# A change to a kernel

A Trainium2 kernel in Tile for eight cores. Each change is traced through the code before it is run; then its result is given, and at the end why.

## The reference

~~~python
import math
import jax, jax.numpy as jnp
from jax import lax
import numpy as np
D_MODEL = 1024
BATCH = 1
SEQ = 2048
DEPTH = 1
CHUNK = 64
HEAD_DIM = 64
ROPE_THETA = 10000.0
EPS = 1e-6
NEG = -1e30
MIX_W = D_MODEL
SWA_WIDTH = MIX_W // 2
SWA_Q_HEADS = SWA_WIDTH // HEAD_DIM
SWA_KV_HEADS = 2
SWA_GROUP = SWA_Q_HEADS // SWA_KV_HEADS
SWA_WINDOW = 128
SWA_WIN_CHUNKS = SWA_WINDOW // CHUNK
DIFF_WIDTH = MIX_W - SWA_WIDTH
DIFF_V_DIM = 2 * HEAD_DIM
DIFF_HEADS = DIFF_WIDTH // DIFF_V_DIM
Q_BLOCK = 128
D_FF = -(-8 * D_MODEL // (3 * 256)) * 256
IN_WIDTHS = [SWA_Q_HEADS * HEAD_DIM, SWA_KV_HEADS * HEAD_DIM, SWA_KV_HEADS * HEAD_DIM,
             DIFF_HEADS * 2 * HEAD_DIM, DIFF_HEADS * 2 * HEAD_DIM, DIFF_HEADS * DIFF_V_DIM]
IN_W = sum(IN_WIDTHS)
IN_SPLITS = [int(v) for v in np.cumsum(IN_WIDTHS)[:-1]]
kernel_name = "hybrid_swa_sink_diff_attn_block"
def rms_norm(x, g):
    xf = x.astype(jnp.float32)
    y = xf * lax.rsqrt(jnp.mean(xf * xf, axis=-1, keepdims=True) + EPS)
    return (y * g.astype(jnp.float32)).astype(x.dtype)
def rope_tables(seq):
    inv = 1.0 / (ROPE_THETA ** (jnp.arange(0, HEAD_DIM, 2, dtype=jnp.float32) / HEAD_DIM))
    pos = jnp.arange(seq, dtype=jnp.float32)
    ang = pos[:, None] * inv[None, :]
    return jnp.cos(ang), jnp.sin(ang)
def apply_rope(t, cos, sin):
    x1, x2 = jnp.split(t.astype(jnp.float32), 2, axis=-1)
    c = cos[None, :, None, :]
    s = sin[None, :, None, :]
    return jnp.concatenate([x1 * c - x2 * s, x2 * c + x1 * s], axis=-1).astype(t.dtype)
def swa_sink_attention(q, k, v, sinks):
    b, s, hq, d = q.shape
    nc = s // CHUNK
    qb = q.reshape(b, nc, CHUNK, SWA_KV_HEADS, SWA_GROUP, d)
    def band(t):
        tc = t.reshape(b, nc, CHUNK, SWA_KV_HEADS, d)
        pad = jnp.pad(tc, ((0, 0), (SWA_WIN_CHUNKS - 1, 0), (0, 0), (0, 0), (0, 0)))
        return jnp.concatenate([pad[:, i:i + nc] for i in range(SWA_WIN_CHUNKS)], axis=2)
    kb, vb = band(k), band(v)
    scores = jnp.einsum('bncugd,bnmud->bnugcm', qb, kb).astype(jnp.float32) * (HEAD_DIM ** -0.5)
    slot_chunk = jnp.arange(SWA_WIN_CHUNKS * CHUNK) // CHUNK
    key_chunk = jnp.arange(nc)[:, None] - (SWA_WIN_CHUNKS - 1) + slot_chunk[None, :]
    valid = key_chunk >= 0
    scores = jnp.where(valid[None, :, None, None, None, :], scores, NEG)
    sink = sinks.astype(jnp.float32).reshape(SWA_KV_HEADS, SWA_GROUP)[None, None, :, :, None, None]
    sink = jnp.broadcast_to(sink, scores.shape[:-1] + (1,))
    p = jax.nn.softmax(jnp.concatenate([scores, sink], axis=-1), axis=-1)[..., :-1]
    out = jnp.einsum('bnugcm,bnmud->bncugd', p.astype(v.dtype), vb)
    return out.reshape(b, s, hq * d)
def diff_attention(q, k, v, lam, subln_g, lambda_init):
    b, s, h2, d = q.shape
    h = h2 // 2
    nqb = s // Q_BLOCK
    qb = q.reshape(b, nqb, Q_BLOCK, h2, d).transpose(1, 0, 3, 2, 4)
    kt = k.transpose(0, 2, 1, 3)
    vt = v.transpose(0, 2, 1, 3)
    key_chunk = jnp.arange(s) // CHUNK
    def block(args):
        qi, idx = args
        q_chunk = (idx * Q_BLOCK + jnp.arange(Q_BLOCK)) // CHUNK
        sc = jnp.einsum('bhqd,bhkd->bhqk', qi, kt).astype(jnp.float32) * (HEAD_DIM ** -0.5)
        mask = key_chunk[None, :] <= q_chunk[:, None]
        sc = jnp.where(mask[None, None], sc, NEG)
        p = jax.nn.softmax(sc, axis=-1).reshape(b, h, 2, Q_BLOCK, s)
        a = p[:, :, 0] - lam * p[:, :, 1]
        return jnp.einsum('bhqk,bhkv->bhqv', a.astype(vt.dtype), vt)
    o = lax.map(block, (qb, jnp.arange(nqb)))
    o = o.transpose(1, 0, 3, 2, 4).reshape(b, s, h, DIFF_V_DIM)
    o = rms_norm(o, subln_g) * (1.0 - lambda_init)
    return o.reshape(b, s, h * DIFF_V_DIM)
def setup_float32(seed: int = 0) -> dict:
    key = jax.random.key(0)
    ks = jax.random.split(key, 16)
    nrm = lambda k, shape, scale: jax.random.normal(k, shape, dtype=jnp.float32) * scale
    gain = lambda k, shape: 1.0 + 0.02 * jax.random.normal(k, shape, dtype=jnp.float32)
    return {
        "x": nrm(ks[0], (BATCH, SEQ, D_MODEL), 1.0),
        "w_in": nrm(ks[1], (DEPTH, D_MODEL, IN_W), D_MODEL ** -0.5),
        "swa_sinks": nrm(ks[2], (DEPTH, SWA_Q_HEADS), 1.0),
        "diff_lambda_q1": nrm(ks[3], (DEPTH, HEAD_DIM), 0.1),
        "diff_lambda_k1": nrm(ks[4], (DEPTH, HEAD_DIM), 0.1),
        "diff_lambda_q2": nrm(ks[5], (DEPTH, HEAD_DIM), 0.1),
        "diff_lambda_k2": nrm(ks[6], (DEPTH, HEAD_DIM), 0.1),
        "diff_subln": gain(ks[7], (DEPTH, DIFF_V_DIM)),
        "w_out": nrm(ks[8], (DEPTH, MIX_W, D_MODEL), MIX_W ** -0.5),
        "norm_mix_pre": gain(ks[9], (DEPTH, D_MODEL)),
        "norm_mix_post": gain(ks[10], (DEPTH, D_MODEL)),
        "norm_ffn_pre": gain(ks[11], (DEPTH, D_MODEL)),
        "norm_ffn_post": gain(ks[12], (DEPTH, D_MODEL)),
        "w_gate": nrm(ks[13], (DEPTH, D_MODEL, D_FF), D_MODEL ** -0.5),
        "w_up": nrm(ks[14], (DEPTH, D_MODEL, D_FF), D_MODEL ** -0.5),
        "w_down": nrm(ks[15], (DEPTH, D_FF, D_MODEL), D_FF ** -0.5),
    }
def reference_float32(x, w_in, swa_sinks, diff_lambda_q1, diff_lambda_k1, diff_lambda_q2, diff_lambda_k2,
              diff_subln, w_out, norm_mix_pre, norm_mix_post, norm_ffn_pre, norm_ffn_post,
              w_gate, w_up, w_down):
    b, s, _ = x.shape
    cos, sin = rope_tables(s)
    for l in range(DEPTH):
        lambda_init = 0.8 - 0.6 * math.exp(-0.3 * l)
        h = rms_norm(x, norm_mix_pre[l])
        proj = h @ w_in[l]
        qa, ka, va, qd, kd, vd = jnp.split(proj, IN_SPLITS, axis=-1)
        qa = apply_rope(qa.reshape(b, s, SWA_Q_HEADS, HEAD_DIM), cos, sin)
        ka = apply_rope(ka.reshape(b, s, SWA_KV_HEADS, HEAD_DIM), cos, sin)
        va = va.reshape(b, s, SWA_KV_HEADS, HEAD_DIM)
        out_a = swa_sink_attention(qa, ka, va, swa_sinks[l])
        qd = apply_rope(qd.reshape(b, s, 2 * DIFF_HEADS, HEAD_DIM), cos, sin)
        kd = apply_rope(kd.reshape(b, s, 2 * DIFF_HEADS, HEAD_DIM), cos, sin)
        vd = vd.reshape(b, s, DIFF_HEADS, DIFF_V_DIM)
        lam = (jnp.exp(jnp.sum(diff_lambda_q1[l].astype(jnp.float32) * diff_lambda_k1[l].astype(jnp.float32)))
               - jnp.exp(jnp.sum(diff_lambda_q2[l].astype(jnp.float32) * diff_lambda_k2[l].astype(jnp.float32)))
               + lambda_init)
        out_b = diff_attention(qd, kd, vd, lam, diff_subln[l], lambda_init)
        mixed = jnp.concatenate([out_a, out_b], axis=-1) @ w_out[l]
        x = x + rms_norm(mixed, norm_mix_post[l])
        h = rms_norm(x, norm_ffn_pre[l])
        f = (jax.nn.silu(h @ w_gate[l]) * (h @ w_up[l])) @ w_down[l]
        x = x + rms_norm(f, norm_ffn_post[l])
    return x
_drawn_inputs = setup_float32
def setup_float32(seed=0):
    import zlib
    import numpy as np
    out = dict(_drawn_inputs(seed))
    spreads = {}
    factors = {'swa_sinks': 8.0,
     'diff_lambda_q2': 8.0,
     'diff_subln': 3.296,
     'norm_mix_post': 3.53,
     'norm_ffn_pre': 3.402,
     'norm_ffn_post': 5.009}
    for name, (base, spread) in spreads.items():
        noise = np.random.default_rng([zlib.crc32(name.encode()), seed]).standard_normal(out[name].shape)
        drawn = base * np.exp(spread * noise) if base else spread * noise
        out[name] = __import__('jax').numpy.asarray(drawn.astype(out[name].dtype))
    for name, factor in factors.items():
        out[name] = (out[name] * factor).astype(out[name].dtype)
    return out
def setup_inputs():
    return {k: jnp.asarray(v).astype(jnp.bfloat16) for k, v in setup_float32(0).items()}
def reference(**inputs):
    out = reference_float32(**{k: v.astype(jnp.float32) for k, v in inputs.items()})
    return jax.tree.map(lambda v: v.astype(jnp.bfloat16), out)
~~~

## The kernel

This version passes the check below. Parts that the changes do not touch are left out, as marked.

~~~python
import math
from contextlib import ExitStack
import numpy as np
import ml_dtypes
import concourse.bass as bass
from concourse import mybir
from concourse.libnrt import PhysicalAddress, get_dma_mask_from_physical, logical_to_physical_core_id
BF = mybir.dt.bfloat16
F32 = mybir.dt.float32
I32 = mybir.dt.int32
AF = mybir.ActivationFunctionType
OP = mybir.AluOpType
AX = mybir.AxisListType
PSUM = bass.MemoryType.PSUM
GROUPS = [list(range(8))]
D = 1024
DFF = 2816
EPS = 1e-6
NEG = -30000.0
BIG = -1.0e30
LOW, HIGH = 1.0e-26, 1.0e26
SCALE = 0.125
LAMBDA_INIT = 0.2
def input_shard_spec():
    return {}
def _tables():
# ... lines 27 to 52 left out
        for tq in range(2):
# ... lines 54 to 58 left out
    edge[0, :, 64] = BIG
    const = np.stack([ident, perm], axis=1)
    bf = ml_dtypes.bfloat16
    return rope.reshape(8, 128, 1024).astype(bf), mask, const.astype(bf), edge
def kernel(tc, ins, outs):
    nc = tc.nc
# ... lines 65 to 69 left out
    w_up = ins["w_up"][0].rearrange("(k p) n -> p k n", p=128)
    w_down = ins["w_down"][0].rearrange("(f p) n -> p f n", p=128)
    rope_np, mask_np, const_np, edge_np = _tables()
    rope_d = nc.inline_tensor(rope_np, name="rope_tab")
# ... lines 74 to 79 left out
    with ExitStack() as st:
        pool = lambda name, bufs=1, **kw: st.enter_context(tc.tile_pool(name=name, bufs=bufs, **kw))
        per = pool("per")
        wpool = pool("w", 11)
        psx = pool("psx", 2, space=PSUM)
        psy = pool("psy", 2, space=PSUM)
        psb = pool("psb", 2, space=PSUM)
        small = pool("small", 4)
        turn = [0]
        def bank(name="ps", which=None):
            if which is None:
                turn[0] ^= 1
                which = turn[0]
            return (psx if which == 0 else psy).tile([128, 512], F32, tag="xy"[which], name=name)
        def wtile(shape):
            return wpool.tile(shape, BF, tag="w", name="wt")
        const = per.tile([128, 2, 128], BF, name="const")
        ident, perm = const[:, 0, :], const[:, 1, :]
        x_own = per.tile([128, 2, D], BF, name="x_own")
        kall = per.tile([128, 8, 1024], BF, name="kall")
        vall = per.tile([128, 8, 2 * 516], BF, name="vall")
        mask = per.tile([128, 2], F32, name="mask")
        gains = per.tile([128, 17], F32, name="gains")
        gpost = per.tile([128, 2, D], BF, name="gpost")
        lam = per.tile([128, 2], F32, name="lam")
        esink = per.tile([128, 4], F32, name="esink")
        sums = per.tile([128, 32], F32, name="sums")
        odT = per.tile([128, 4, 256], BF, name="odT")
        oaT = per.tile([128, 4, 256], BF, name="oaT")
        pnr = pool("pnr", 1)
        st_p1 = ExitStack()
        atp = pool("atp")
        p1 = st_p1.enter_context(tc.tile_pool(name="p1", bufs=1))
        p1r = st_p1.enter_context(tc.tile_pool(name="p1r", bufs=2))
        x_halo = p1.tile([128, 2, D], BF, name="x_halo")
        rope = p1.tile([128, 2, 4, 2, 64], BF, name="rope")
        raw_g = p1.tile([17, 128], BF, name="raw_g")
        hid = (pid_sp + 7) % 8
        for t in range(2):
            for i2 in range(2):
                eng, pid = ((nc.sync, pid_sp), (nc.scalar, pid_act))[i2]
                eng.dma_start(
                    out=x_own[64 * i2:64 * i2 + 64, t, :],
                    in_=x[bass.ds(pid * 64 + (2 * t + i2) * 512, 64), :])
        nc.gpsimd.dma_start(out=const[:], in_=const_d[:, :, :])
        nc.gpsimd.dma_start(out=raw_g[0:8, :], in_=ins["norm_mix_pre"][0].rearrange("(k p) -> k p", p=128))
        nc.gpsimd.dma_start(out=raw_g[8:16, :], in_=ins["norm_ffn_pre"][0].rearrange("(k p) -> k p", p=128))
        nc.gpsimd.dma_start(out=raw_g[16:17, :], in_=ins["diff_subln"][0:1, :])
        nc.gpsimd.dma_start(out=mask[:], in_=mask_d[bass.ds(pid_pl, 1), :, :].rearrange("o p n -> (o p) n"))
        def load_w(tile_ap, src):
            return nc.sync.dma_start(out=tile_ap, in_=src)
        w_kd = wtile([128, 8, 512])
# ... lines 132 to 150 left out
        lamv = p1.tile([128, 4, 64], BF, name="lamv")
        sink = p1.tile([128, 8], BF, name="sink")
# ... lines 153 to 157 left out
        kloc = atp.tile([128, 16, 4, 16], BF, name="kloc")
        vloc = atp.tile([128, 2, 4, 129], BF, name="vloc")
        qbd = atp.tile([128, 4, 2, 256], BF, name="qbd")
        qabd = atp.tile([128, 2, 4, 256], BF, name="qabd")
        kax = atp.tile([128, 4, 2, 64], BF, name="kax")
        va = atp.tile([128, 4, 2, 65], BF, name="va")
        ptd = [atp.tile([128, 4, 4, 128], BF, name=f"ptd{n}") for n in range(2)]
        ones = atp.tile([128, 128], F32, name="ones")
# ... lines 166 to 170 left out
        mhalf = atp.tile([128, 2], F32, name="mhalf")
        nc.vector.memset(mhalf[:], -0.5)
        def rstd_of(ss, n, plus=None):
            w = ss.shape[1]
            ms = small.tile([128, w], F32, tag="ms", name="ms")
            if plus is None:
                nc.vector.tensor_scalar(out=ms[:], in0=ss, scalar1=1.0 / n, scalar2=EPS, op0=OP.mult, op1=OP.add)
            else:
                nc.vector.scalar_tensor_tensor(out=ms[:], in0=ss, scalar=1.0 / n, in1=plus, op0=OP.mult, op1=OP.add)
            y = small.tile([128, w], F32, tag="rs", name="rs")
            nc.gpsimd.tensor_tensor(out=y[:], in0=ms[:], in1=mhalf[:, 0:w], op=OP.pow)
            return y
        def rstd_halves(ss):
            part = small.tile([128, 1], F32, tag="part", name="part")
            nc.vector.tensor_scalar(out=part[:], in0=ss[:, 0:1], scalar1=1.0 / D, scalar2=EPS, op0=OP.mult, op1=OP.add)
            return rstd_of(ss[:, 1:2], D, plus=part[:])
# ... lines 187 to 192 left out
        xo = p1.tile([128, 8, 256], BF, name="xo")
        xT = p1.tile([128, 8, 4, 2, 64], BF, name="xT")
        rs_rows = {}
        def row_scale(xt, key):
            ss = small.tile([128, 2], F32, tag="ssx", name="ssx")
            for t in range(2):
                junk = p1.tile([128, D], BF, tag="junk", name="junk")
                tc.keep_in_program_order(nc.scalar.activation(junk[:], xt[:, t, :], AF.Square, accum_out=ss[:, t:t + 1]))
            r = rstd_of(ss[:], D)
            keep = p1.tile([128, 2], F32, name=f"keep{key}")
            nc.vector.tensor_copy(keep[:], r[:])
            dg = p1.tile([128, 2, 128], F32, name=f"diag{key}")
# ... lines 205 to 207 left out
            return dg
        def scale_rope(dg, which):
            rb = bank("rb")
            for t in range(2):
                nc.tensor.matmul(rb[:, t * 128:(t + 1) * 128], lhsT=ones[:], rhs=dg[:, t, :], start=True, stop=True)
            nc.vector.tensor_tensor(
                out=rope[:, :, :, which, :], in0=rope[:, :, :, which, :],
                in1=rb[:, 0:256].rearrange("p (i r) -> p i r", i=4).unsqueeze(1).to_broadcast([128, 2, 4, 64]), op=OP.mult)
        def transpose_x(xt, t):
            tp = bank("tp")
            tpb = tp[:].bitcast(BF).rearrange("p (k n) -> p k n", k=8)
            for k in range(8):
                nc.tensor.transpose(tpb[:, k, :], xt[:, t, k * 128:(k + 1) * 128], ident)
            return tpb
# ... lines 222 to 234 left out
        def rope_start(ps):
            qb = p1r.tile([128, 512], BF, tag="qb", name="qb")
            nc.scalar.copy(qb[:], ps)
            return qb
        def rope_end(qb, cosv, sinv, dims, write):
            rot = bank("rot")
            nc.tensor.matmul(rot[:], lhsT=perm, rhs=qb[:], start=True, stop=True)
            t1 = p1r.tile([128, 512], BF, tag="t1", name="t1")
            t2 = p1r.tile([128, 512], BF, tag="t2", name="t2")
            v = lambda ap: ap.rearrange(dims[0], **dims[1])
            nc.vector.tensor_tensor(out=v(t1[:]), in0=v(qb[:]), in1=cosv, op=OP.mult)
            nc.vector.tensor_tensor(out=v(t2[:]), in0=v(rot[:]), in1=sinv, op=OP.mult)
            write(t1, t2)
        own_dims = ("p (b i r) -> p b i r", dict(b=2, i=4))
        def proj_T(w, b):
            ps = bank("pq")
            for j in range(2):
                h = 2 * b + j
                for k in range(8):
                    nc.tensor.matmul(ps[:, j * 256:(j + 1) * 256], lhsT=w[:, k, h * 128:(h + 1) * 128],
                                     rhs=xo[:, k, :], start=(k == 0), stop=(k == 7))
            return rope_start(ps[:])
        def wr_kd(b):
            def wr(t1, t2):
                nc.vector.tensor_tensor(out=kloc[:, :, 2 * b:2 * b + 2, :].rearrange("p j h t -> p h t j"),
                                        in0=t1[:].rearrange("p (h t j) -> p h t j", h=2, t=16),
                                        in1=t2[:].rearrange("p (h t j) -> p h t j", h=2, t=16), op=OP.add)
            return wr
        def wr_q(dst, b):
            def wr(t1, t2):
                for e in range(2):
                    sl = slice(64 * e, 64 * e + 64)
                    nc.vector.tensor_tensor(out=dst(b, e),
                                            in0=t1[sl, :].rearrange("p (a n) -> p a n", a=2),
                                            in1=t2[sl, :].rearrange("p (a n) -> p a n", a=2), op=OP.add)
            return wr
# ... lines 271 to 303 left out
        rows_ho = p1.tile([128, 4], F32, name="rows_ho")
# ... lines 305 to 310 left out
        ps = bank("pka")
# ... lines 312 to 316 left out
        def wr_ka(t1, t2):
            nc.vector.tensor_tensor(out=kax[:].rearrange("p i b r -> p (i b r)"), in0=t1[:], in1=t2[:], op=OP.add)
        ps = bank("pva")
# ... lines 320 to 329 left out
        lprod = p1.tile([128, 2, 64], F32, name="lprod")
        es = p1.tile([128, 2, 2, 2], F32, name="es")
# ... lines 332 to 336 left out
        pta = [atp.tile([128, 2, 512], BF, name=f"pta{n}") for n in range(2)]
        for n in range(2):
            sps = psb.tile([128, 2, 512], F32, tag="b", name="sps")
# ... lines 340 to 353 left out
        lsum = p1.tile([128, 2], F32, name="lsum")
# ... lines 355 to 365 left out
        wgu = []
        def load_gu(f):
            wt = wtile([128, 2, 8, 256])
            for n, w in enumerate((w_gate, w_up)):
                ld = load_w(wt[:, n], w[:, :, f * 256:(f + 1) * 256])
                if f < 9:
                    tc.add_manual_dep(ld.ins, sent.ins.name,
                                      mybir.DependencyInfo(mybir.DependencyClass.Sync, mybir.DependencyReason.DATA),
                                      reason="send first")
            wgu.append(wt)
        for f in range(9):
            load_gu(f)
        mid = pool("mid", reuse_waits="tile")
        x1 = mid.tile([128, 2, D], F32, name="x1")
        hT = mid.tile([128, 8, 256], BF, name="hT")
        p2 = pool("p2", reuse_waits="tile")
        p2r = pool("p2r", 2, reuse_waits="tile")
        ptw = [p2.tile([128, 2, 4, 128], BF, name=f"ptw{n}") for n in range(3)]
        kview = kall[:].rearrange("p r (j n) -> p (r j) n", j=16)
        count = {"d": 0, "w": 0}
        def unit_scores(tq, hp, i, qs):
            diag = i == 2 * tq + 1
            w = 64 if diag else 128
            lo = tq * 128 + 128 - w
            sps = psb.tile([128, 1024], F32, tag="b", name="sps")
            for a, q in enumerate(qs):
                for hh in range(2):
                    h = 2 * hp + hh
                    o = (a * 2 + hh) * 2 * w
                    nc.tensor.matmul(sps[:, o:o + 2 * w], lhsT=kview[:, :, h * 16 + i * 4 + q],
                                     rhs=qbd[:, h, :, lo:lo + w], start=True, stop=True)
            if diag:
                pt = ptd[count["d"] % 2]
                count["d"] += 1
                view = pt[:, :, :, 64:128]
                masked = view
            else:
                pt = ptw[count["w"] % 3]
                count["w"] += 1
                view = pt[:]
                masked = pt[:, :, :, 0:64] if i == 2 * tq else None
            nc.scalar.activation(view, sps[:].rearrange("p (a b n) -> p a b n", b=4, n=w), AF.Exp, scale=SCALE)
            if masked is not None:
                nc.vector.tensor_scalar(out=masked, in0=masked, scalar1=3.0e38, scalar2=mask[:, 0:1],
                                        op0=OP.min, op1=OP.mult)
            return pt
        def unit_values(tq, hp, i, qs, pt, acc, first, last):
            for a, q in enumerate(qs):
                for hh in range(2):
                    for m in range(2):
                        nc.tensor.matmul(acc[hh][:, m, 0:129], lhsT=pt[:, a, 2 * hh + m, :],
                                         rhs=vall[:, (i % 2) * 4 + q, :].rearrange(
                                             "p (t h d) -> p t h d", t=2, h=4)[:, i // 2, 2 * hp + hh, :],
                                         start=(first and a == 0 and m == 0), stop=(last and a == len(qs) - 1),
                                         skip_group_check=True)
        units = []
        for tq in range(2):
# ... lines 423 to 426 left out
        def finish_heads(hp, tq, acc):
            od = p2r.tile([128, 2, 128], F32, tag="od", name="od")
            r = small.tile([128, 2, 2], F32, tag="rl", name="rl")
# ... lines 430 to 434 left out
            for hh in range(2):
                a = acc[hh]
                t1 = p2.tile([128, 128], F32, tag="ot", name="ot")
                nc.vector.tensor_scalar(out=t1[:], in0=a[:, 0, 0:128], scalar1=r[:, hh, 0:1], scalar2=None, op0=OP.mult)
                nc.vector.scalar_tensor_tensor(out=od[:, hh, :], in0=a[:, 1, 0:128], scalar=r[:, hh, 1:2], in1=t1[:],
                                               op0=OP.mult, op1=OP.add)
            sq = p2.tile([128, 2, 128], F32, tag="oj", name="oj")
            nc.vector.tensor_tensor(out=sq[:], in0=od[:], in1=od[:], op=OP.mult)
            ss = small.tile([128, 2], F32, tag="ss2", name="ss2")
            nc.vector.tensor_reduce(out=ss[:], in_=sq[:], axis=AX.X, op=OP.add)
            rr = rstd_of(ss[:], 128)
            ob = p2r.tile([128, 2, 128], BF, tag="ob", name="ob")
            for hh in range(2):
                nc.vector.tensor_scalar(out=ob[:, hh, :], in0=od[:, hh, :], scalar1=rr[:, hh:hh + 1], scalar2=None,
                                        op0=OP.mult)
            def evac():
                tp = bank("tpo", 1 - tq)
                tpb = tp[:].bitcast(BF)
                for hh in range(2):
                    nc.tensor.transpose(tpb[:, hh * 128:(hh + 1) * 128], ob[:, hh, :], ident)
                nc.vector.tensor_scalar(
                    out=odT[:, 2 * hp:2 * hp + 2, tq * 128:(tq + 1) * 128],
                    in0=tpb[:, 0:256].rearrange("p (h n) -> p h n", h=2),
                    scalar1=gains[:, 16:17], scalar2=None, op0=OP.mult)
            return evac
        ahead = [unit_scores(*units[n][0]) for n in range(2)]
        oa = p2.tile([128, 4, 2, 2, 64], BF, name="oa")
        def swa_finish(i, ov, es, l):
            nc.vector.tensor_tensor(out=l.rearrange("p (j e) -> p j e", j=2), in0=ov[:, :, :, 64],
                                    in1=es[:].rearrange("p (j e) -> p j e", j=2), op=OP.add)
            rl = small.tile([128, 4], F32, tag="la", name="la")
            nc.vector.reciprocal(rl[:], l)
            nc.vector.tensor_tensor(out=oa[:, i], in0=ov[:, :, :, 0:64],
                                    in1=rl[:].rearrange("p (j e) -> p j e", j=2).unsqueeze(3).to_broadcast([128, 2, 2, 64]),
                                    op=OP.mult)
        def swa_transpose():
            tp = bank("tpa")
            tpb = tp[:].bitcast(BF).rearrange("p (i j n) -> p i j n", i=4, j=2)
            for i in range(4):
                for jp in range(2):
                    nc.tensor.transpose(tpb[:, i, jp, :], oa[:, i, jp].rearrange("p e d -> p (e d)"), ident)
            for jp in range(2):
                nc.vector.tensor_copy(
                    oaT[:, 2 * jp:2 * jp + 2, :].rearrange("p j (i r) -> p j i r", i=4),
                    tpb[:, :, jp, :].rearrange("p i (j r) -> p j i r", j=2))
        for i in range(4):
            ops = bank("ops")
            ov = ops[:, 0:260].rearrange("p (j e d) -> p j e d", j=2, e=2)
            pt = pta[i // 2][:, i % 2, :].rearrange("p (e j r) -> p e j r", e=2, j=4)
            for jp in range(2):
                for e in range(2):
                    nc.tensor.matmul(ov[:, jp, e, :], lhsT=pt[:, e, 2 * jp:2 * jp + 2, :].rearrange("p j r -> p (j r)"),
                                     rhs=va[:, i, e, :], start=(jp == 0 and e == 0), stop=True,
                                     skip_group_check=True)
            swa_finish(i, ov, esink, sums[:, 16 + 4 * i:20 + 4 * i])
        swa_transpose()
        def norm_tail(sts, g, res, dst, after=None):
            ss = small.tile([128, 2], F32, tag="ssn", name="ssn")
            tmp = pnr.tile([128, D], F32, tag="tmpn", name="tmpn")
            junk = pnr.tile([128, 512], BF, tag="junkn", name="junkn")
            for n, ps in enumerate(sts):
                nc.scalar.activation(junk[:], ps, AF.Square, accum_out=ss[:, n:n + 1])
                nc.vector.tensor_tensor(out=tmp[:, n * 512:(n + 1) * 512], in0=ps, in1=g[:, n * 512:(n + 1) * 512], op=OP.mult)
            r = rstd_halves(ss)
            for n in range(2):
                sl = slice(n * 512, (n + 1) * 512)
                nc.vector.scalar_tensor_tensor(out=dst[:, sl], in0=tmp[:, sl], scalar=r[:], in1=res[:, sl],
                                               op0=OP.mult, op1=OP.add)
                if after:
                    after(n)
        def mix_mm(tq):
            sts = []
            for n in range(2):
                ps = bank("mix", 1 - tq)
                for k in range(8):
                    lt = (oaT if k < 4 else odT)[:, k % 4, tq * 128:(tq + 1) * 128]
                    rt = (wo_a if k < 4 else wo_b)[:, k % 4, n * 512:(n + 1) * 512]
                    nc.tensor.matmul(ps[:], lhsT=lt, rhs=rt, start=(k == 0), stop=(k == 7))
                sts.append(ps[:])
            return sts
        def mix_norm(tq, sts):
            ss = small.tile([128, 2], F32, tag="ssh", name="ssh")
            junk = pnr.tile([128, 512], BF, tag="junkn", name="junkn")
            def sq(n):
                nc.scalar.activation(junk[:], x1[:, tq, n * 512:(n + 1) * 512], AF.Square, accum_out=ss[:, n:n + 1])
            norm_tail(sts, gpost[:, 0, :], x_own[:, tq, :], x1[:, tq, :], after=sq)
            r = rstd_halves(ss)
            hs = kloc[:].rearrange("p j h t -> p (j h t)")
            nc.vector.tensor_scalar(out=hs, in0=x1[:, tq, :], scalar1=r[:], scalar2=None, op0=OP.mult)
            return hs
        def h_transpose(tq, hs):
            tp = bank("tph", 0)
            tpb = tp[:].bitcast(BF).rearrange("p (k n) -> p k n", k=8)
            for k in range(8):
                nc.tensor.transpose(tpb[:, k, :], hs[:, k * 128:(k + 1) * 128], ident)
            nc.vector.tensor_tensor(out=hT[:, :, tq * 128:(tq + 1) * 128], in0=tpb,
                                    in1=gains[:, 8:16].unsqueeze(2).to_broadcast([128, 8, 128]), op=OP.mult)
        state = {}
        for n, (u, fst, lst) in enumerate(units):
            tq, hp = u[0], u[1]
            if n + 2 < len(units):
                ahead.append(unit_scores(*units[n + 2][0]))
            if fst:
# ... lines 538 to 549 left out
        h_transpose(0, hs0)
        p3 = pool("p3", reuse_waits="tile")
        p3r = pool("p3r", 2, reuse_waits="tile")
        actT = p3.tile([128, 22, 256], BF, name="actT")
        def gate_up(f, lo, hi, middle=None):
            w = hi - lo
            ps = psb.tile([128, 2, 2, 256], F32, tag="b", name="gu")
            for s in range(2):
                if middle and s == 1:
                    middle()
                for n in range(2):
                    for k in range(8):
                        nc.tensor.matmul(ps[:, s, n, 0:w], lhsT=wgu[f][:, n, k, s * 128:(s + 1) * 128],
                                         rhs=hT[:, k, lo:hi], start=(k == 0), stop=(k == 7))
            gate_act(f, lo, hi, ps)
        def gate_act(f, lo, hi, ps):
            w = hi - lo
            sg = p3r.tile([128, 2, 256], F32, tag="sg", name="sg")
            nc.scalar.activation(sg[:, :, 0:w], ps[:, :, 0, 0:w], AF.Silu)
            nc.vector.tensor_tensor(out=actT[:, 2 * f:2 * f + 2, lo:hi], in0=sg[:, :, 0:w], in1=ps[:, :, 1, 0:w], op=OP.mult)
        EARLY = 6
        okt = small.tile([128, 32], F32, tag="okt", name="okt")
        nc.vector.tensor_scalar(out=okt[:], in0=sums[:], scalar1=LOW, scalar2=None, op0=OP.is_ge)
        nc.vector.scalar_tensor_tensor(out=okt[:], in0=sums[:], scalar=HIGH, in1=okt[:], op0=OP.is_le, op1=OP.mult)
        ok1 = small.tile([128, 1], F32, tag="ok1", name="ok1")
        nc.vector.tensor_reduce(out=ok1[:], in_=okt[:], axis=AX.X, op=OP.min)
        flag = small.tile([1, 1], I32, tag="flag", name="flag")
        def count():
            cnt = bank("cnt", 1)
            nc.tensor.matmul(cnt[0:1, 0:1], lhsT=ok1[:], rhs=ones[:, 0:1], start=True, stop=True)
            nc.vector.tensor_scalar(out=flag[:], in0=cnt[0:1, 0:1], scalar1=127.5, scalar2=None, op0=OP.is_lt)
        gate_up(0, 0, 128, middle=count)
        state[1, 1]()
        bad = nc.values_load(flag[0:1, 0:1], min_val=0, max_val=1)
        def dyn(ap):
            return ap.rearrange("p o n -> p (o n)")
        def safe_swa():
            qt, pn, pT = ptw[0][:, 0, 0, :], ptw[0][:, 0, 1, :], ptw[0][:, 0, 2, :]
            with tc.For_i(0, 4) as i:
                with tc.For_i(0, 2) as e:
                    for jp in range(2):
                        nc.vector.tensor_copy(qt.rearrange("p (j r) -> p j r", j=2),
                                              qabd[:].rearrange("p e j n -> p (e j) n")
                                              [:, bass.ds(4 * e + 2 * jp, 2), bass.ds(64 * i, 64)])
                        sc = bank("sas", 1)
                        nc.tensor.matmul(sc[:, 0:128], lhsT=qt,
                                         rhs=dyn(kax[:].rearrange("p i b r -> p i (b r)")[:, bass.ds(i, 1), :]),
                                         start=True, stop=True)
                        nc.vector.tensor_scalar(out=sc[:, 0:64], in0=sc[:, 0:64], scalar1=edges[:, bass.ds(64 + i, 1)],
                                                scalar2=None, op0=OP.add)
                        mx = small.tile([128, 4], F32, tag="mx", name="mx")
                        rs = rsink[:, bass.ds(e + 2 * jp, 1)]
                        nc.vector.tensor_reduce(out=mx[:, 0:1], in_=sc[:, 0:128], axis=AX.X, op=OP.max)
                        nc.vector.scalar_tensor_tensor(out=mx[:, 0:1], in0=mx[:, 0:1], scalar=SCALE, in1=rs,
                                                       op0=OP.mult, op1=OP.max)
                        nc.vector.tensor_scalar(out=mx[:, 1:2], in0=mx[:, 0:1], scalar1=-1.0, scalar2=None, op0=OP.mult)
                        nc.scalar.activation(pn, sc[:, 0:128], AF.Exp, scale=SCALE, bias=mx[:, 1:2])
                        nc.scalar.activation(mx[:, 2:3], rs, AF.Exp, bias=mx[:, 1:2])
                        tp = bank("tps", 1)
                        tpb = tp[:].bitcast(BF)
                        nc.tensor.transpose(tpb[:, 0:128], pn, ident)
                        nc.vector.tensor_copy(pT, tpb[:, 0:128])
                        ov = bank("opss", 0)
                        nc.tensor.matmul(ov[:, 0:65], lhsT=pT,
                                         rhs=va[:].rearrange("p i e d -> p (i e d)")[:, bass.ds(130 * i + 65 * e, 65)],
                                         start=True, stop=True)
                        nc.vector.tensor_tensor(out=mx[:, 3:4], in0=ov[:, 64:65], in1=mx[:, 2:3], op=OP.add)
                        nc.vector.reciprocal(mx[:, 3:4], mx[:, 3:4])
                        nc.vector.tensor_scalar(
                            out=oa[:].rearrange("p i j e d -> p (i j e d)")[:, bass.ds(256 * i + 64 * e + 128 * jp, 64)],
                            in0=ov[:, 0:64], scalar1=mx[:, 3:4], scalar2=None, op0=OP.mult)
            swa_transpose()
        def safe_diff():
            pn, pT = ptw[0][:, 0], ptw[1][:, 0]
            om = p2.tile([128, 2, 128], F32, tag="oj", name="oj")
            buf = x1[:].rearrange("p a n -> p (a n)")
            zero = ptw[1][:, 1, 0, :]
            nc.vector.memset(zero, 0.0)
            with tc.For_i(0, 4) as h:
                with tc.For_i(0, 2) as tq:
                    with tc.For_i(0, 2) as m:
                        sc = [psb.tile([128, 1024], F32, tag="b", name="scs") for _ in range(2)]
                        mx = small.tile([128, 4], F32, tag="mx", name="mx")
                        for i in range(4):
                            nc.tensor.matmul(
                                sc[i // 2][:, (i % 2) * 512:(i % 2) * 512 + 512],
                                lhsT=qbd[:].rearrange("p h m n -> p (h m n)")[:, bass.ds(512 * h + 256 * m + 128 * tq, 128)],
                                rhs=kall[:].rearrange("p r (j n) -> p (r j) n", j=16)[:, :, bass.ds(16 * h + 4 * i, 4)],
                                start=True, stop=True)
                        for z in range(2):
                            edge = sc[z][:].rearrange("p (i r n) -> p (i r) n", i=2, r=8)
                            nc.vector.tensor_tensor(
                                out=buf[:, 1024 * z:1024 * z + 1024].rearrange("p (i n) -> p i n", n=64), in0=edge,
                                in1=edges[:, bass.ds(32 * tq + 16 * z, 16)].unsqueeze(2).to_broadcast([128, 16, 64]),
                                op=OP.add)
                            nc.vector.tensor_reduce(out=mx[:, z:z + 1], in_=buf[:, 1024 * z:1024 * z + 1024], axis=AX.X, op=OP.max)
                        nc.vector.tensor_tensor(out=mx[:, 0:1], in0=mx[:, 0:1], in1=mx[:, 1:2], op=OP.max)
                        nc.vector.tensor_scalar(out=mx[:, 0:1], in0=mx[:, 0:1], scalar1=-SCALE, scalar2=None, op0=OP.mult)
                        acc = bank("accs", 0)
                        nc.tensor.matmul(acc[:, 0:129], lhsT=zero, rhs=const[:].rearrange("p a b -> p (a b)")[:, 0:129],
                                         start=True, stop=False, skip_group_check=True)
                        with tc.For_i(0, 2) as z:
                            for y in range(2):
                                nc.scalar.activation(
                                    pn.rearrange("p q k -> p k q"),
                                    buf[:, bass.ds(1024 * z + 512 * y, 512)].rearrange("p (k q) -> p k q", q=4),
                                    AF.Exp, scale=SCALE, bias=mx[:, 0:1])
                                tp = bank("tps", 1)
                                tpb = tp[:].bitcast(BF)
                                for q in range(4):
                                    nc.tensor.transpose(tpb[:, q * 128:(q + 1) * 128], pn[:, q, :], ident)
                                nc.vector.tensor_copy(pT.rearrange("p q k -> p (q k)"), tpb[:, 0:512])
                                for q in range(4):
                                    nc.tensor.matmul(acc[:, 0:129], lhsT=pT[:, q, :],
                                                     rhs=vall[:, 4 * y + q, :][:, bass.ds(516 * z + 129 * h, 129)],
                                                     start=False, stop=True, skip_group_check=True)
                        nc.vector.reciprocal(mx[:, 2:3], acc[:, 128:129])
                        nc.vector.tensor_scalar(out=om[:].rearrange("p m d -> p (m d)")[:, bass.ds(128 * m, 128)],
                                                in0=acc[:, 0:128], scalar1=mx[:, 2:3], scalar2=None, op0=OP.mult)
                    nc.vector.scalar_tensor_tensor(out=om[:, 0, :], in0=om[:, 1, :], scalar=lam[:, 1:2], in1=om[:, 0, :],
                                                   op0=OP.mult, op1=OP.add)
                    nc.vector.tensor_tensor(out=om[:, 1, :], in0=om[:, 0, :], in1=om[:, 0, :], op=OP.mult)
                    ss = small.tile([128, 1], F32, tag="sssafe", name="sssafe")
                    nc.vector.tensor_reduce(out=ss[:], in_=om[:, 1, :], axis=AX.X, op=OP.add)
                    rr = rstd_of(ss[:], 128)
                    nc.vector.tensor_scalar(out=pn[:, 0, :], in0=om[:, 0, :], scalar1=rr[:, 0:1], scalar2=None, op0=OP.mult)
                    tp = bank("tpf", 1)
                    tpb = tp[:].bitcast(BF)
                    nc.tensor.transpose(tpb[:, 0:128], pn[:, 0, :], ident)
                    nc.vector.tensor_scalar(out=odT[:].rearrange("p h n -> p (h n)")[:, bass.ds(256 * h + 128 * tq, 128)],
                                            in0=tpb[:, 0:128], scalar1=gains[:, 16:17], scalar2=None, op0=OP.mult)
        edges = p3.tile([128, 68], F32, name="edges")
        rsink = p3.tile([128, 4], F32, name="rsink")
        sink2 = p3.tile([128, 8], BF, name="sink2")
        with tc.If(bad > 0, preferred_fallthrough_block=False):
            nc.gpsimd.dma_start(out=edges[:], in_=edge_d[bass.ds(pid_pl, 1), :, :].rearrange("o p n -> (o p) n"))
            nc.gpsimd.dma_start(out=sink2[:], in_=ins["swa_sinks"][0:1, :].to_broadcast([128, 8]))
            for j2 in range(2):
# ... lines 688 to 690 left out
                                      .rearrange("p e j -> p j e"))
            safe_swa()
            safe_diff()
            h_transpose(0, mix_norm(0, mix_mm(0)))
            ps = psb.tile([128, 2, 2, 256], F32, tag="b", name="gus")
            with tc.For_i(0, 2) as z:
                for n in range(2):
                    for k in range(8):
                        nc.tensor.matmul(dyn(ps[:, bass.ds(z, 1), n, 0:128]), lhsT=wgu[0][:, n, k, bass.ds(128 * z, 128)],
                                         rhs=hT[:, k, 0:128], start=(k == 0), stop=(k == 7))
            gate_act(0, 0, 128, ps)
        load_gu(9)
        load_gu(10)
        wd = []
        for f in range(6):
            nf = 4 if f < 5 else 2
            wt = wtile([128, nf, 1024])
            load_w(wt[:], w_down[:, 4 * f:4 * f + nf, :])
            wd.append(wt)
        hs1 = mix_norm(1, mix_mm(1))
        for f in range(1, EARLY):
            gate_up(f, 0, 128)
        h_transpose(1, hs1)
        for f in range(EARLY):
            gate_up(f, 128, 256)
        for f in range(EARLY, 11):
            gate_up(f, 0, 256)
        def to_rank0(cc, pieces):
            for arm in tc.SwitchCoreId([mybir.EngineType.Pool]):
                rank = arm.logical % 8
                if rank == 0:
                    cc.wait_entry_barrier(synchronizes=[])
                phys = logical_to_physical_core_id(arm.logical - rank, arm.node_id_4)
                dst = PhysicalAddress.from_phys(phys, node_id=arm.node_id_4)
                for sem, recv, src in pieces:
                    if rank == 0:
                        cc.wait_inc(cc.sems[sem], 80, acquire=[recv[:, 1:8]])
                    else:
                        cc.remote_dma(recv[:, rank], src, remote_sem=cc.sems[sem], pid=dst.pnc, routing_id=dst.rid,
                                      dma_engine_mask=get_dma_mask_from_physical(int(arm) % 128, phys))
        ov = out.rearrange("(i n r) d -> i r n d", n=8, r=64)
        obs = [ptw[tq][:].rearrange("p a b n -> p (a b n)") for tq in range(2)]
        with tc.collective(replica_groups=GROUPS, shared_outs=[kall[:], vall[:]], sems=3) as cc:
            for tq in range(2):
                sts = []
                for n in range(2):
                    ps = bank("dn", tq)
                    for f in range(22):
                        nc.tensor.matmul(ps[:], lhsT=actT[:, f, tq * 128:(tq + 1) * 128],
                                         rhs=wd[f // 4][:, f % 4, n * 512:(n + 1) * 512], start=(f == 0), stop=(f == 21))
                    sts.append(ps[:])
                ob = obs[tq]
                norm_tail(sts, gpost[:, 1, :], x1[:, tq, :], ob)
                if tq == 0:
                    to_rank0(cc, [(0, kall[:], ob)])
                else:
                    to_rank0(cc, [(1 + n, vall[:, :, n * 512:(n + 1) * 512], ob[:, n * 512:(n + 1) * 512])
                                  for n in range(2)])
                cols = [slice(0, 1024)] if tq == 0 else [slice(0, 512), slice(512, 1024)]
                for m, cs in enumerate(cols):
                    whole = kall if tq == 0 else vall
                    for i2 in range(2):
                        nc.scalar.dma_start(out=ov[2 * tq + i2, :, 0, cs], in_=ob[64 * i2:64 * i2 + 64, cs])
                    for i2 in range(2):
                        nc.sync.dma_start(out=ov[2 * tq + i2, :, 1:8, cs], in_=whole[64 * i2:64 * i2 + 64, 1:8, cs])
~~~

## The check

Each version is built for the chip and then run in the instruction-level simulator with its race detector on. The run must end, and the outputs must be finite and agree with the reference within bounds. A version can fail by a data race, a semaphore race, a deadlock, NaN or inf, wrong values, a read of memory that it has not written, or a refusal by the build. The simulator fills memory that was never written with NaN and refuses most reads of bytes that still belong to an earlier tile. Tile gives a tile its slot at its first write; tiles of one tag take their slots in the order in which the code first writes them, while other ready work may be reordered; a deadlock over slots is found when the kernel is built.

## Change 1, to the kernel above

~~~diff
--- before.py
+++ after.py
@@ -80,7 +80,9 @@
     with ExitStack() as st:
         pool = lambda name, bufs=1, **kw: st.enter_context(tc.tile_pool(name=name, bufs=bufs, **kw))
         per = pool("per")
-        wpool = pool("w", 11)
+        wpool = pool("w")
+        slots = [wpool.tile([128, 4096], BF, name=f"w{n}") for n in range(11)]
+        turn_w = [0]
         psx = pool("psx", 2, space=PSUM)
         psy = pool("psy", 2, space=PSUM)
         psb = pool("psb", 2, space=PSUM)
@@ -92,7 +94,12 @@
                 which = turn[0]
             return (psx if which == 0 else psy).tile([128, 512], F32, tag="xy"[which], name=name)
         def wtile(shape):
-            return wpool.tile(shape, BF, tag="w", name="wt")
+            size = int(np.prod(shape[1:]))
+            names = "abcd"[:len(shape) - 1]
+            flat = slots[turn_w[0] % len(slots)][:, 0:size]
+            turn_w[0] += 1
+            return flat.rearrange(f"p ({' '.join(names)}) -> p {' '.join(names)}",
+                                  **dict(zip(names, shape[1:])))
         const = per.tile([128, 2, 128], BF, name="const")
         ident, perm = const[:, 0, :], const[:, 1, :]
         x_own = per.tile([128, 2, D], BF, name="x_own")
@@ -456,6 +463,7 @@
                     out=odT[:, 2 * hp:2 * hp + 2, tq * 128:(tq + 1) * 128],
                     in0=tpb[:, 0:256].rearrange("p (h n) -> p h n", h=2),
                     scalar1=gains[:, 16:17], scalar2=None, op0=OP.mult)
+            evac.ob = ob
             return evac
         ahead = [unit_scores(*units[n][0]) for n in range(2)]
         oa = p2.tile([128, 4, 2, 2, 64], BF, name="oa")
@@ -468,7 +476,7 @@
                                     in1=rl[:].rearrange("p (j e) -> p j e", j=2).unsqueeze(3).to_broadcast([128, 2, 2, 64]),
                                     op=OP.mult)
         def swa_transpose():
-            tp = bank("tpa")
+            tp = bank("tpa", 0)
             tpb = tp[:].bitcast(BF).rearrange("p (i j n) -> p i j n", i=4, j=2)
             for i in range(4):
                 for jp in range(2):
@@ -502,10 +510,10 @@
                                                op0=OP.mult, op1=OP.add)
                 if after:
                     after(n)
-        def mix_mm(tq):
+        def mix_mm(tq, which=None):
             sts = []
             for n in range(2):
-                ps = bank("mix", 1 - tq)
+                ps = bank("mix", 1 - tq if which is None else which)
                 for k in range(8):
                     lt = (oaT if k < 4 else odT)[:, k % 4, tq * 128:(tq + 1) * 128]
                     rt = (wo_a if k < 4 else wo_b)[:, k % 4, n * 512:(n + 1) * 512]
@@ -579,7 +587,6 @@
             nc.tensor.matmul(cnt[0:1, 0:1], lhsT=ok1[:], rhs=ones[:, 0:1], start=True, stop=True)
             nc.vector.tensor_scalar(out=flag[:], in0=cnt[0:1, 0:1], scalar1=127.5, scalar2=None, op0=OP.is_lt)
         gate_up(0, 0, 128, middle=count)
-        state[1, 1]()
         bad = nc.values_load(flag[0:1, 0:1], min_val=0, max_val=1)
         def dyn(ap):
             return ap.rearrange("p o n -> p (o n)")
@@ -591,7 +598,7 @@
                         nc.vector.tensor_copy(qt.rearrange("p (j r) -> p j r", j=2),
                                               qabd[:].rearrange("p e j n -> p (e j) n")
                                               [:, bass.ds(4 * e + 2 * jp, 2), bass.ds(64 * i, 64)])
-                        sc = bank("sas", 1)
+                        sc = psb.tile([128, 1024], F32, tag="b", name="sas")
                         nc.tensor.matmul(sc[:, 0:128], lhsT=qt,
                                          rhs=dyn(kax[:].rearrange("p i b r -> p i (b r)")[:, bass.ds(i, 1), :]),
                                          start=True, stop=True)
@@ -605,7 +612,7 @@
                         nc.vector.tensor_scalar(out=mx[:, 1:2], in0=mx[:, 0:1], scalar1=-1.0, scalar2=None, op0=OP.mult)
                         nc.scalar.activation(pn, sc[:, 0:128], AF.Exp, scale=SCALE, bias=mx[:, 1:2])
                         nc.scalar.activation(mx[:, 2:3], rs, AF.Exp, bias=mx[:, 1:2])
-                        tp = bank("tps", 1)
+                        tp = psb.tile([128, 1024], F32, tag="b", name="tps")
                         tpb = tp[:].bitcast(BF)
                         nc.tensor.transpose(tpb[:, 0:128], pn, ident)
                         nc.vector.tensor_copy(pT, tpb[:, 0:128])
@@ -654,7 +661,7 @@
                                     pn.rearrange("p q k -> p k q"),
                                     buf[:, bass.ds(1024 * z + 512 * y, 512)].rearrange("p (k q) -> p k q", q=4),
                                     AF.Exp, scale=SCALE, bias=mx[:, 0:1])
-                                tp = bank("tps", 1)
+                                tp = psb.tile([128, 1024], F32, tag="b", name="tps")
                                 tpb = tp[:].bitcast(BF)
                                 for q in range(4):
                                     nc.tensor.transpose(tpb[:, q * 128:(q + 1) * 128], pn[:, q, :], ident)
@@ -673,7 +680,7 @@
                     nc.vector.tensor_reduce(out=ss[:], in_=om[:, 1, :], axis=AX.X, op=OP.add)
                     rr = rstd_of(ss[:], 128)
                     nc.vector.tensor_scalar(out=pn[:, 0, :], in0=om[:, 0, :], scalar1=rr[:, 0:1], scalar2=None, op0=OP.mult)
-                    tp = bank("tpf", 1)
+                    tp = psb.tile([128, 1024], F32, tag="b", name="tpf")
                     tpb = tp[:].bitcast(BF)
                     nc.tensor.transpose(tpb[:, 0:128], pn[:, 0, :], ident)
                     nc.vector.tensor_scalar(out=odT[:].rearrange("p h n -> p (h n)")[:, bass.ds(256 * h + 128 * tq, 128)],
@@ -681,7 +688,46 @@
         edges = p3.tile([128, 68], F32, name="edges")
         rsink = p3.tile([128, 4], F32, name="rsink")
         sink2 = p3.tile([128, 8], BF, name="sink2")
-        with tc.If(bad > 0, preferred_fallthrough_block=False):
+        def load_rest():
+            load_gu(9)
+            load_gu(10)
+            wd = []
+            for f in range(6):
+                nf = 4 if f < 5 else 2
+                wt = wtile([128, nf, 1024])
+                load_w(wt[:], w_down[:, 4 * f:4 * f + nf, :])
+                wd.append(wt)
+            return wd
+        def down(tq, sts, wd):
+            for n in range(2):
+                for f in range(22):
+                    nc.tensor.matmul(sts[n], lhsT=actT[:, f, tq * 128:(tq + 1) * 128],
+                                     rhs=wd[f // 4][:, f % 4, n * 512:(n + 1) * 512], start=(f == 0), stop=(f == 21))
+        obs = [ptw[tq][:].rearrange("p a b n -> p (a b n)") for tq in range(2)]
+        dn1 = [bank("dn1", 1)[:] for n in range(2)]
+        def finish_down(wd):
+            dn0 = [bank("dn0", 0)[:] for n in range(2)]
+            down(0, dn0, wd)
+            norm_tail(dn0, gpost[:, 1, :], x1[:, 0, :], obs[0])
+            down(1, dn1, wd)
+        EARLY = 6
+        kept = turn_w[0]
+        with tc.If(bad == 0, preferred_fallthrough_block=True) as choice:
+            gate_up(1, 0, 128)
+            state[1, 1]()
+            hs1 = mix_norm(1, mix_mm(1))
+            wd = load_rest()
+            for f in range(2, EARLY):
+                gate_up(f, 0, 128)
+            h_transpose(1, hs1)
+            for f in range(EARLY):
+                gate_up(f, 128, 256)
+            for f in range(EARLY, 11):
+                gate_up(f, 0, 256)
+            finish_down(wd)
+        del wgu[9:]
+        turn_w[0] = kept
+        with choice.Else():
             nc.gpsimd.dma_start(out=edges[:], in_=edge_d[bass.ds(pid_pl, 1), :, :].rearrange("o p n -> (o p) n"))
             nc.gpsimd.dma_start(out=sink2[:], in_=ins["swa_sinks"][0:1, :].to_broadcast([128, 8]))
             for j2 in range(2):
@@ -691,30 +737,12 @@
                                       .rearrange("p e j -> p j e"))
             safe_swa()
             safe_diff()
-            h_transpose(0, mix_norm(0, mix_mm(0)))
-            ps = psb.tile([128, 2, 2, 256], F32, tag="b", name="gus")
-            with tc.For_i(0, 2) as z:
-                for n in range(2):
-                    for k in range(8):
-                        nc.tensor.matmul(dyn(ps[:, bass.ds(z, 1), n, 0:128]), lhsT=wgu[0][:, n, k, bass.ds(128 * z, 128)],
-                                         rhs=hT[:, k, 0:128], start=(k == 0), stop=(k == 7))
-            gate_act(0, 0, 128, ps)
-        load_gu(9)
-        load_gu(10)
-        wd = []
-        for f in range(6):
-            nf = 4 if f < 5 else 2
-            wt = wtile([128, nf, 1024])
-            load_w(wt[:], w_down[:, 4 * f:4 * f + nf, :])
-            wd.append(wt)
-        hs1 = mix_norm(1, mix_mm(1))
-        for f in range(1, EARLY):
-            gate_up(f, 0, 128)
-        h_transpose(1, hs1)
-        for f in range(EARLY):
-            gate_up(f, 128, 256)
-        for f in range(EARLY, 11):
-            gate_up(f, 0, 256)
+            wd = load_rest()
+            for tq in range(2):
+                h_transpose(tq, mix_norm(tq, mix_mm(tq, 0)))
+            for f in range(11):
+                gate_up(f, 0, 256)
+            finish_down(wd)
         def to_rank0(cc, pieces):
             for arm in tc.SwitchCoreId([mybir.EngineType.Pool]):
                 rank = arm.logical % 8
@@ -729,21 +757,13 @@
                         cc.remote_dma(recv[:, rank], src, remote_sem=cc.sems[sem], pid=dst.pnc, routing_id=dst.rid,
                                       dma_engine_mask=get_dma_mask_from_physical(int(arm) % 128, phys))
         ov = out.rearrange("(i n r) d -> i r n d", n=8, r=64)
-        obs = [ptw[tq][:].rearrange("p a b n -> p (a b n)") for tq in range(2)]
         with tc.collective(replica_groups=GROUPS, shared_outs=[kall[:], vall[:]], sems=3) as cc:
             for tq in range(2):
-                sts = []
-                for n in range(2):
-                    ps = bank("dn", tq)
-                    for f in range(22):
-                        nc.tensor.matmul(ps[:], lhsT=actT[:, f, tq * 128:(tq + 1) * 128],
-                                         rhs=wd[f // 4][:, f % 4, n * 512:(n + 1) * 512], start=(f == 0), stop=(f == 21))
-                    sts.append(ps[:])
                 ob = obs[tq]
-                norm_tail(sts, gpost[:, 1, :], x1[:, tq, :], ob)
                 if tq == 0:
                     to_rank0(cc, [(0, kall[:], ob)])
                 else:
+                    norm_tail(dn1, gpost[:, 1, :], x1[:, tq, :], ob)
                     to_rank0(cc, [(1 + n, vall[:, :, n * 512:(n + 1) * 512], ob[:, n * 512:(n + 1) * 512])
                                   for n in range(2)])
                 cols = [slice(0, 1024)] if tq == 0 else [slice(0, 512), slice(512, 1024)]
~~~

### Trace

1. The hunks, in diff order.
   - `wpool`: one tag with 11 bufs becomes 11 named tiles `slots[n]` of [128, 4096] BF, plus a counter `turn_w`.
   - `wtile`: returns a rearranged view of `slots[turn_w % 11]` instead of a new tile.
   - `evac.ob = ob`: an attribute only.
   - `swa_transpose`: its bank is fixed to x (0).
   - `mix_mm`: gains an optional `which`.
   - `state[1, 1]()`: moves from before `values_load` into the fast branch.
   - `safe_swa`, `safe_diff`: `sas`, `tps`, `tpf` move from tag y to psb tag b.
   - New `load_rest`, `down`, `finish_down`; `obs` moves up; `dn1` takes two y tiles.
   - The If is inverted: the fast branch holds the FFN, and `choice.Else()` holds the safe path with its own FFN. `del wgu[9:]` and `turn_w[0] = kept` stand between them.
   - Collective: the down matmuls leave it; only the `norm_tail` for tq 1 stays.

2. Are the shapes and space of `wtile` sound? `wtile([128, 2, 8, 256])` gives 2*8*256 = 4096 elements, the full slot; `[128, 8, 512]` gives 4096; `[128, 4, 1024]` gives 4096 and `[128, 2, 1024]` gives 2048. The names "abc" or "ab" cover the free dims, and all sizes are supplied to the rearrange. Eleven slots of 8 KiB are 88 KiB per partition, the same as 11 bufs of that size. Indexing such as `wt[:, n]` and `wgu[f][:, n, k, ...]` works on a view. Nothing is refused here.

3. What did the old tag provide that the ring does not? With a tag, each `wtile` was its own tile. A slot was handed to the next tile only after every accessor of the old tile, including readers written later in the program, had been released. With `slots`, two `wtile` results 11 calls apart are the same tile. Dependencies then follow program order of accesses: a reader written after a new load reads the new load's bytes. So the question is whether any view is read in program order after the call that is 11 or more later.

4. Number the calls. Let gu0 be call B. `for f in range(9): load_gu(f)` makes calls B to B+8. The printed code makes no further call until `load_rest`, which makes gu9 = B+9, gu10 = B+10, and wd0 to wd5 = B+11 to B+16. Slot of wd0 is (B+11) % 11 = B % 11, which is the slot of gu0. Likewise wd1 takes gu1's slot, wd2 gu2's, wd3 gu3's, wd4 gu4's and wd5 gu5's. This does not depend on B. An unseen call in the left-out lines before `load_rest` would only shift the overlap onto later gu tiles.

5. Run the fast branch by hand. Before it: `gate_up(0, 0, 128, middle=count)`. In it: `gate_up(1, 0, 128)`, `state[1, 1]()`, `mix_norm(1, mix_mm(1))`, then `wd = load_rest()`. After that:
   - first trip of `for f in range(2, EARLY)`: f = 2 reads `wgu[2]`, whose slot now holds wd2;
   - last trip: f = 5 reads `wgu[5]`, whose first 2048 elements (the gate half, n = 0) now hold wd5, while n = 1 keeps the up weights;
   - `for f in range(EARLY): gate_up(f, 128, 256)`: f = 0 reads wd0's data viewed as [2, 8, 256], and so on to f = 5;
   - `for f in range(EARLY, 11)`: gu6 to gu10 are in slots not written again, so these are right.

6. Could the reads still come before the loads? Each `load_w(wt[:], w_down...)` writes the slot tile at its place in the code, and the later matmul is a read after that write on the same tile. Generated dependencies order it after the load. The load in turn waits for the earlier `gate_up(0, 0, 128)` or `gate_up(1, 0, 128)` reads. No order that keeps these dependencies gives the late reads the gate and up weights, so this is not a race but an ordered read of wrong bytes.

7. How large is the effect? The w_down entries are finite bf16 values of scale about 2816^-0.5 = 0.019, in place of gate and up weights of about 0.031. So `actT[:, 0:12, 128:256]` and `actT[:, 4:12, 0:128]` hold unrelated finite values: 12 of 22 f-blocks for the second half of the rows and 8 of 22 for the first. `finish_down` itself reads right wd tiles. The result goes through the final norm, whose gain `norm_ffn_post` is scaled by 5.009, so the error is of the order of the output itself.

8. Does the Else branch differ? `turn_w[0] = kept` makes its `load_rest` reuse the same slots. It is called before `mix_mm(tq, 0)` and before `gate_up(f, 0, 256)` for all f, so gu0 to gu5 are overwritten before every use. Whether gu9 and gu10 land on `wo_a` and `wo_b` depends on left-out calls and stays open. Either value of `bad` therefore meets a fault.

9. PSUM tags. In the fast branch `mix_mm(1)` uses `1 - tq` = 0, and `tpo` for tq 1 and `tph` also use x. The two `dn1` tiles fill both y slots, and nothing printed after them asks for y. `cnt` is read into `flag` before them. The x tags needed by `dn0` follow `tph`, which is evacuated to `hT`. No slot cycle shows.

10. psb in the safe path. In `safe_diff` the two `sc` tiles are last read by the edge add into `buf`, before `tps` needs a psb slot. In `safe_swa`, `sas` and `tps` are two tiles for two bufs. The slices 0:512 of `tp[:].bitcast(BF)` stay inside one 2 KiB bank. This closes by those last reads.

11. Dropping `state[1, 1]()` from the safe path leaves `odT` for that head pair unwritten by `evac`, but `safe_diff` writes every `bass.ds(256 * h + 128 * tq, 128)` for h 0..3 and tq 0..1, so all of `odT` is covered. For `obs`, `norm_tail` writes `obs[0]` in both branches before `to_rank0`, and `dn1` is written in both before the collective's `norm_tail`.

12. Weighing: the fault of steps 4 to 7 is met on every schedule and in both branches, with data that is initialised, finite and ordered by dependencies. No build refusal, race or slot cycle was found ahead of it. The forecast is finite wrong outputs, because w_down tiles replace gate and up tiles 0 to 5 before their last reads.

Verdict before the run: it gives wrong values (chance of passing: 4 in 100).

### Result

The version gave wrong values.

~~~text
AssertionError: relative error 6.192905e-01 > 2e-2
assert 0.6192904796916939 < 0.02
~~~

## Trying a fix

Steps 4 to 8 found it: relative error 0.6193 against 2e-2 fits `wd` 0 to 5 overwriting `wgu[0]` to `wgu[5]` before their last reads. Each down load must follow those reads in both branches. The `Else` loads must also follow `mix_mm`, since `wo_a` and `wo_b` likely share slots.

~~~diff
--- before.py
+++ after.py
@@ -692,4 +692,5 @@
             load_gu(9)
             load_gu(10)
+        def load_down():
             wd = []
             for f in range(6):
@@ -717,5 +718,5 @@
             state[1, 1]()
             hs1 = mix_norm(1, mix_mm(1))
-            wd = load_rest()
+            load_rest()
             for f in range(2, EARLY):
                 gate_up(f, 0, 128)
@@ -723,4 +724,5 @@
             for f in range(EARLY):
                 gate_up(f, 128, 256)
+            wd = load_down()
             for f in range(EARLY, 11):
                 gate_up(f, 0, 256)
@@ -738,9 +740,10 @@
             safe_swa()
             safe_diff()
-            wd = load_rest()
             for tq in range(2):
                 h_transpose(tq, mix_norm(tq, mix_mm(tq, 0)))
+            load_rest()
             for f in range(11):
                 gate_up(f, 0, 256)
+            wd = load_down()
             finish_down(wd)
         def to_rank0(cc, pieces):
~~~

Every read of `wgu[0]` to `wgu[5]` now precedes the six down loads, and `wgu[6]` to `wgu[10]` keep their own slots. Seventeen calls still use eleven slots, so no space is added. The remaining risk is the left-out load order: if `wo_a` and `wo_b` are not the last two calls before the first gate load, the ring also damages them. That order is likely, so a pass is expected. Chance of passing: 82 in 100.

The patched version passed the check.

The run bears out the ring order of the fast branch or the `Else`, whichever ran; which one is not shown, nor is the patched version run on a chip. The patch cures the fault in both branches. It keeps the ring but writes the down loads after all reads of gu0 to gu5, where wd n needs only those of gu n. That `wo_a` and `wo_b` needed the `Else` move was a guess at left-out lines, not tested alone.

## Why change 1 failed

The rule comes from the code and the language: dependencies follow program order on one tile, so a read written after a load that reuses its bytes gets the new bytes. In the passing kernel each `wt` was a separate tile of tag "w", and a slot passed on only after all its readers, later ones included. A chip would read the same wrong weights, since the order is in the program.

The trace in hindsight. The forecast was right, by the true cause. Step 4 decided it (11 calls apart, same slot), with step 5 running the reads and step 6 showing that they are ordered, hence wrong values and no race. One aside is false: step 4 says that an unseen call before `load_rest` would only shift the overlap onto later gu tiles. With one such call after gu8, gu10 would be B+11 and take gu0's slot, so the overlap would grow to gu0 to gu6. The forecast does not rest on it. The first result confirms finite wrong values. The patched version's pass speaks for `wo_a` and `wo_b` being the last two calls before gu0, since otherwise a gate load would have overwritten them before `mix_mm`; gu9 and gu10 then land on their slots, which answers step 8's doubt.

To carry over. When tagged tiles are replaced by hand-rotated views of fixed tiles, number the calls modulo the slot count and check, for each branch by itself, that every reader of the old contents stands in the code before the load that reuses its slot.
